# A change to a kernel

A Trainium2 kernel in Tile for eight cores. Each change is traced through the code before it is run; then its result is given, and at the end why.

## The inputs

From the reference program:

~~~python
D_MODEL = 1024
BATCH = 1
SEQ = 2048
DEPTH = 2
GRID_W = 64
CTX_LEN = 256
N_MIXERS = 2
N_A = (DEPTH + 1) // 2
N_B = DEPTH // 2
N_HEADS = 8
NOPE_DIM = 128
ROPE_DIM = 64
V_DIM = 128
Q_LORA = 384
KV_LORA = 256
ATTN_W = N_HEADS * V_DIM
MLA_IN = Q_LORA + KV_LORA + ROPE_DIM + ATTN_W
ROPE_BASE = 10000.0
Q_BLOCK = 128
CONV_W = D_MODEL
CONV_K = 31
CONV_PAD = CONV_K // 2
EPS = 1e-6
kernel_name = "hybrid_mla_conformer_prefix_dit"
_drawn_inputs = setup_float32
def setup_float32(seed: int = 0) -> dict:
    key = jax.random.key(0)
    ks = iter(jax.random.split(key, 32))
    f32 = jnp.float32
    def nrm(shape, scale):
        return jax.random.normal(next(ks), shape, f32) * scale
    d = D_MODEL
    return {
        "x": nrm((BATCH, SEQ, d), 1.0),
        "c": nrm((BATCH, d), 1.0),
        "ctx": nrm((BATCH, CTX_LEN, d), 1.0),
        "c_ctx": nrm((d,), 1.0),
        "w_mod": nrm((DEPTH, d, 3 * d), 0.3 * d ** -0.5),
        "b_mod": nrm((DEPTH, 3 * d), 0.01),
        "g_pre": 1.0 + nrm((DEPTH, d), 0.02),
        "g_post": 1.0 + nrm((DEPTH, d), 0.02),
        "mla_w_in": nrm((N_A, d, MLA_IN), d ** -0.5),
        "mla_g_q": 1.0 + nrm((N_A, Q_LORA), 0.02),
        "mla_w_uq": nrm((N_A, Q_LORA, N_HEADS * (NOPE_DIM + ROPE_DIM)), Q_LORA ** -0.5),
        "mla_g_kv": 1.0 + nrm((N_A, KV_LORA), 0.02),
        "mla_w_ukv": nrm((N_A, KV_LORA, N_HEADS * (NOPE_DIM + V_DIM)), KV_LORA ** -0.5),
        "mla_w_o": nrm((N_A, ATTN_W, d), ATTN_W ** -0.5),
        "cv_w_in": nrm((N_B, d, 3 * CONV_W), d ** -0.5),
        "cv_w_dw": nrm((N_B, CONV_K, 1, CONV_W), CONV_K ** -0.5),
        "cv_b_dw": nrm((N_B, CONV_W), 0.01),
        "cv_g_ln": 1.0 + nrm((N_B, CONV_W), 0.02),
        "cv_b_ln": nrm((N_B, CONV_W), 0.01),
        "cv_w_o": nrm((N_B, CONV_W, d), CONV_W ** -0.5),
    }
def setup_float32(seed=0):
    import zlib
    import numpy as np
    out = dict(_drawn_inputs(seed))
    spreads = {}
    factors = {'ctx': 5.01,
     'c_ctx': 3.106,
     'b_mod': 3.262,
     'g_pre': 8.0,
     'g_post': 8.0,
     'mla_g_q': 8.0,
     'mla_g_kv': 8.0,
     'cv_b_dw': 46.778,
     'cv_g_ln': 35.909,
     'cv_b_ln': 64.0}
    for name, (base, spread) in spreads.items():
        noise = np.random.default_rng([zlib.crc32(name.encode()), seed]).standard_normal(out[name].shape)
        drawn = base * np.exp(spread * noise) if base else spread * noise
        out[name] = __import__('jax').numpy.asarray(drawn.astype(out[name].dtype))
    for name, factor in factors.items():
        out[name] = (out[name] * factor).astype(out[name].dtype)
    return out
def setup_inputs():
    return {k: jnp.asarray(v).astype(jnp.bfloat16) for k, v in setup_float32(0).items()}
~~~

## The kernel

This version passes the check below. Parts that the changes do not touch are left out, as marked.

~~~python
import math
import numpy as np
import concourse.bass as bass
from concourse import mybir
ACT = mybir.ActivationFunctionType
ALU = mybir.AluOpType
AX = mybir.AxisListType
BF = mybir.dt.bfloat16
F16 = mybir.dt.float16
F32 = mybir.dt.float32
CORES = ("core_a", "core_b", "hbm")
GROUPS = [list(range(8))]
EPS = 1e-6
NT = 320
def input_shard_spec():
    return {
        "ctx": (None, CORES, None),
        "w_mod": (None, None, CORES),
        "b_mod": (None, CORES),
        "mla_w_uq": (None, None, CORES),
        "mla_w_ukv": (None, None, CORES),
# ... lines 22 to 33 left out
def kernel(tc, ins, outs):
# ... lines 35 to 40 left out
    mask_np = np.ones((8, 128, 32), np.float16)
# ... lines 42 to 46 left out
    tq_d = nc.inline_tensor(tq_np, name="ropeq")
    tk_d = nc.inline_tensor(tk_np, name="ropek")
    mask_d = nc.inline_tensor(mask_np, name="halomask")
    e_d = nc.inline_tensor(e_np, name="foldmat")
    i32_d = nc.inline_tensor(i32_np, name="eyestack")
    eye_d = nc.inline_tensor(eye_np, name="eye16")
    u_dram = nc.dram_tensor("u_scratch", [1024, 288], F16, kind="Internal")
    wd_dram = nc.dram_tensor("wd_scratch", [1024, 32], BF, kind="Internal")
    pool_cm = tc.sbuf_pool(name="sb", bufs=1)
    psum_cm = tc.psum_pool(name="ps", bufs=1)
    with pool_cm as sb, psum_cm as ps:
        cur = [0]
        def alloc(shape, dt, name, at=None):
            n = mybir.dt.size(dt)
            for s in shape[1:]:
                n *= s
            n = (n + 31) // 32 * 32
            if at is None:
                off = cur[0]
                cur[0] += n
            else:
                off = at[0]
                at[0] += n
            return sb.tile(shape, dt, name=name, offset=off)
        banks = [ps.tile([128, 512], F32, name=f"bank{i}") for i in range(8)]
        ident = alloc([128, 128], F16, "ident")
        identb = alloc([128, 128], BF, "identb")
        ones = alloc([128, 128], BF, "ones")
        emat = alloc([128, 128], F16, "emat")
        i32m = alloc([128, 32], F16, "i32m")
        maskt = alloc([128, 32], F16, "maskt")
        eps = alloc([128, 1], F32, "eps")
        vecs = alloc([128, 56], F32, "vecs")
        mall0 = alloc([128, 8, 6], F32, "mall0")
        mall1 = alloc([128, 8, 4], F32, "mall1")
        msend0 = alloc([128, 6], F32, "msend0")
        msend1 = alloc([128, 4], F32, "msend1")
        coef = alloc([128, 64], F32, "coef")
        gp1 = alloc([1, 1024], BF, "gp1")
        gg1bc = alloc([128, 1024], F16, "gg1bc")
        xT = alloc([128, 8, NT], BF, "xT")
        sg = alloc([128, 8, 288], F16, "sg")
        wo = alloc([128, 8, 1024], BF, "wo")
        cwo = alloc([128, 8, 1024], BF, "cwo")
        wc = alloc([128, 256, 32], F16, "wc")
        osend = alloc([128, 8, 288], F16, "osend")
        ot = alloc([128, 8, 288], F16, "ot")
        small = alloc([128, 64], F32, "small")
        r1 = [cur[0]]
        win = alloc([128, 8, 1728], BF, "win", r1)
        wm0 = alloc([128, 8, 384], BF, "wm0", r1)
        wm1 = alloc([128, 8, 384], BF, "wm1", r1)
        wkr = alloc([128, 8, 128], BF, "wkr", r1)
        r1_end = r1[0]
        r1b = [cur[0]]
        cwin = alloc([128, 8, 3072], BF, "cwin", r1b)
        r1_end = max(r1_end, r1b[0])
        r2_start = r1_end
        r2 = [r2_start]
        kvall = alloc([128, 3, 8, 288], F16, "kvall", r2)
        cqall = alloc([128, 3, 8, 256], F16, "cqall", r2)
# ... lines 108 to 115 stand in the diff
        csig = alloc([128, 2, 8], F32, "csig", r2f)
        bmt = alloc([1, 2, 384], BF, "bmt", r2f)
        rs0 = alloc([128, NT], F16, "rs0", r2f)
        lnt = alloc([128, NT], F32, "lnt", r2f)
        lsq = alloc([128, 5, 288], BF, "lsq", r2f)
        rsq = alloc([128, 2, 288], F16, "rsq", r2f)
        kvsend = alloc([128, 3, 288], F16, "kvsend", r2f)
        cqsend = alloc([128, 3, 256], F16, "cqsend", r2f)
        tk = alloc([128, 288], F16, "tk", r2f)
        abk = alloc([128, 288], F16, "abk", r2f)
        gsig = alloc([128, 2, 288], F16, "gsig", r2f)
        wd = alloc([32, 1024], BF, "wd", r2f)
        wdT = alloc([128, 8, 32], BF, "wdT", r2f)
        wv = alloc([128, 8, 4, 8], BF, "wv", r2f)
        r2a = [r2f[0]]
        uq = alloc([128, 3, 256], BF, "uq", r2a)
        ukv = alloc([128, 2, 256], BF, "ukv", r2a)
        qn = alloc([128, 2048], F16, "qn", r2a)
        qr = alloc([128, 2048], F16, "qr", r2a)
        kn = alloc([128, 2304], F16, "kn", r2a)
        v = alloc([128, 18, 129], F16, "v", r2a)
        r2b = [r2[0]]
        tq = alloc([128, 2048], F16, "tq", r2a)
        ab = alloc([128, 512], F16, "ab", r2b)
# ... lines 140 to 146 stand in the diff
        ysq = alloc([128, 8, 288], BF, "ysq", r2c)
        x1 = alloc([128, 8, 288], F16, "x1", r2c)
        h1 = alloc([128, 8, 288], F16, "h1", r2c)
        rsy = alloc([128, 288], F16, "rsy", r2c)
        rs1 = alloc([128, 288], F16, "rs1", r2c)
        lny = alloc([128, 288], F32, "lny", r2c)
        x1tok = alloc([128, 2, 1024], F16, "x1tok", r2c)
        usb = alloc([128, 8, 288], F16, "usb", r2c)
        usig = alloc([128, 2, 288], F16, "usig", r2c)
        ush = alloc([128, 2, 4, 264], F16, "ush", r2c)
        gs = alloc([128, 8, 256], F16, "gs", r2c)
        cT = alloc([128, 8, 256], F16, "cT", r2c)
        csq = alloc([128, 8, 256], BF, "csq", r2c)
        cTb = alloc([128, 8, 256], BF, "cTb", r2c)
        mu = alloc([128, 256], F32, "mu", r2c)
        mu16 = alloc([128, 256], F16, "mu16", r2c)
        var = alloc([128, 256], F32, "var", r2c)
        rl = alloc([128, 256], F16, "rl", r2c)
        zsig = alloc([128, 2, 256], F16, "zsig", r2c)
        z = alloc([128, 8, 256], F16, "z", r2c)
        yf = alloc([128, 2, 1024], F32, "yf", r2c)
# ... lines 168 to 405 stand in the diff
            yp = banks[m % 4][:, 0:288]
            for k in range(8):
                nc.tensor.matmul(yp, lhsT=wo[:, k, 128 * m:128 * m + 128], rhs=og[:, k, :], start=k == 0, stop=k == 7)
            nc.scalar.activation(ysq[:, m, :], yp, ACT.Square)
            nc.vector.tensor_scalar(yg[:, m, :], yp, gg0[:, m:m + 1], None, op0=ALU.mult)
            nc.tensor.matmul(sy, lhsT=ones[:], rhs=ysq[:, m, :], start=m == 0, stop=m == 7)
        rstd(rsy[:], sy, lny[:], 1024)
        nc.vector.tensor_tensor(yg[:], yg[:], rsy[:].unsqueeze(1).to_broadcast([128, 8, 288]), op=ALU.mult)
        nc.vector.tensor_tensor(x1[:], yg[:], xT[:, :, 0:288], op=ALU.add)
        s1 = banks[6][:, 0:288]
        for m in range(8):
            nc.scalar.activation(ysq[:, m, :], x1[:, m, :], ACT.Square)
            nc.tensor.matmul(s1, lhsT=ones[:], rhs=ysq[:, m, :], start=m == 0, stop=m == 7)
        rstd(rs1[:], s1, lny[:], 1024)
        m1 = mall1[:, :, 0:3]
        m1c = coef[:, 40:64]
        nc.vector.tensor_copy(m1c.rearrange("p (r i) -> p r i", i=3), m1)
        nc.vector.scalar_tensor_tensor(a1, m1c[:, 8:16], 1.0, G_PRE1, op0=ALU.add, op1=ALU.mult)
        nc.vector.tensor_tensor(og[:], x1[:], rs1[:].unsqueeze(1).to_broadcast([128, 8, 288]), op=ALU.mult)
        for k in range(8):
            nc.vector.tensor_scalar(h1[:, k, :], og[:, k, :], a1[:, k:k + 1], m1c[:, k:k + 1], op0=ALU.mult, op1=ALU.add)
        nc.vector.tensor_tensor(h1[:, :, 0:32], h1[:, :, 0:32], maskt[:].unsqueeze(1).to_broadcast([128, 8, 32]), op=ALU.mult)
        def conv(m):
# ... lines 429 to 433 left out
            cp = banks[6 + m % 2]
            for j in range(8):
                for g in range(4):
                    nc.tensor.matmul(cp[32 * g:32 * g + 32, 0:256], lhsT=wc[:, (m * 4 + g) * 8 + j, :], rhs=uu[:, g, j:j + 256], start=j == 0, stop=j == 7, tile_position=(0, 32 * g))
            nc.scalar.activation(cT[:, m, :], cp[:, 0:256], ACT.Identity, bias=B_DW[:, m:m + 1])
            nc.scalar.activation(csq[:, m, :], cp[:, 0:256], ACT.Square, bias=B_DW[:, m:m + 1])
        for m in range(8):
            b0 = banks[(m % 2) * 3][:, 0:288]
            b1 = banks[(m % 2) * 3 + 1][:, 0:288]
            b2 = banks[(m % 2) * 3 + 2][:, 0:256]
            for k in range(8):
                nc.tensor.matmul(b1, lhsT=cwin[:, k, 1024 + 128 * m:1152 + 128 * m], rhs=h1[:, k, :], start=k == 0, stop=k == 7)
            for k in range(8):
                nc.tensor.matmul(b0, lhsT=cwin[:, k, 128 * m:128 * m + 128], rhs=h1[:, k, :], start=k == 0, stop=k == 7)
            for k in range(8):
                nc.tensor.matmul(b2, lhsT=cwin[:, k, 2048 + 128 * m:2176 + 128 * m], rhs=h1[:, k, 32:288], start=k == 0, stop=k == 7)
            sgm = usig[:, m % 2, :]
            nc.scalar.activation(sgm, b1, ACT.Sigmoid)
            nc.vector.tensor_tensor(usb[:, m, 16:272], b0[:, 32:288], sgm[:, 32:288], op=ALU.mult)
            nc.vector.tensor_tensor(usb[:, m, 0:16], b0[:, 0:16], sgm[:, 0:16], op=ALU.mult)
            nc.vector.tensor_tensor(usb[:, m, 272:288], b0[:, 16:32], sgm[:, 16:32], op=ALU.mult)
            nc.scalar.activation(gs[:, m, :], b2, ACT.Sigmoid)
            nc.vector.tensor_tensor(gs[:, m, :], b2, gs[:, m, :], op=ALU.mult)
            conv(m)
        for t in range(2):
            tp = banks[t][:].bitcast(F16)
            for k in range(8):
                nc.tensor.transpose(tp[:, 128 * k:128 * k + 128], x1[:, k, 32 + 128 * t:160 + 128 * t], ident[:])
            nc.vector.tensor_copy(x1tok[:, t, :], tp)
        sm = banks[2][:, 0:256]
        s2 = banks[3][:, 0:256]
        for m in range(8):
            nc.tensor.matmul(sm, lhsT=ones[:], rhs=cT[:, m, :], start=m == 0, stop=m == 7)
        for m in range(8):
            nc.tensor.matmul(s2, lhsT=ones[:], rhs=csq[:, m, :], start=m == 0, stop=m == 7)
        nc.vector.tensor_scalar(mu[:], sm, 1.0 / 1024, None, op0=ALU.mult)
        nc.vector.tensor_copy(mu16[:], mu[:])
        nc.vector.tensor_tensor(var[:], mu[:], mu[:], op=ALU.mult)
        nc.vector.scalar_tensor_tensor(var[:], s2, 1.0 / 1024, var[:], op0=ALU.mult, op1=ALU.subtract)
        nc.vector.tensor_scalar(var[:], var[:], 0.0, None, op0=ALU.max)
        rstd(rl[:], var[:], mu[:], 1)
        nc.vector.tensor_tensor(cT[:], cT[:], mu16[:].unsqueeze(1).to_broadcast([128, 8, 256]), op=ALU.subtract)
        nc.vector.tensor_tensor(cT[:], cT[:], rl[:].unsqueeze(1).to_broadcast([128, 8, 256]), op=ALU.mult)
        for m in range(8):
            nc.vector.tensor_scalar(cTb[:, m, :], cT[:, m, :], G_LN[:, m:m + 1], B_LN[:, m:m + 1], op0=ALU.mult, op1=ALU.add)
            zs = zsig[:, m % 2, :]
            nc.scalar.activation(zs, cTb[:, m, :], ACT.Sigmoid)
            nc.vector.tensor_tensor(csq[:, m, :], cTb[:, m, :], zs, op=ALU.mult)
            nc.vector.tensor_tensor(cTb[:, m, :], csq[:, m, :], gs[:, m, :], op=ALU.mult)
        gcol = coef[:, 32:40]
        nc.vector.tensor_copy(gcol, m1c[:, 16:24])
        for k in range(8):
            dg = csq[:, k, 0:128]
            nc.vector.tensor_scalar(dg, identb[:], gcol[:, k:k + 1], None, op0=ALU.mult)
            nc.tensor.matmul(banks[(k // 4)][:, 128 * (k % 4):128 * (k % 4) + 128], lhsT=ones[:], rhs=dg, start=True, stop=True)
        for i in range(2):
            nc.vector.tensor_copy(gg1bc[:, 512 * i:512 * i + 512], banks[i][:])
        for i in range(2):
            nc.tensor.matmul(banks[4 + i][:], lhsT=ones[0:1, :], rhs=gp1[0:1, 512 * i:512 * i + 512], start=True, stop=True)
            nc.vector.tensor_tensor(gg1bc[:, 512 * i:512 * i + 512], banks[4 + i][:], gg1bc[:, 512 * i:512 * i + 512], op=ALU.mult)
        for t in range(2):
            for i in range(2):
                bk = banks[2 * t + i]
# ... lines 497 to 502 left out
            for i in range(2):
                bk = banks[2 * t + i]
# ... lines 505 to 509 left out
~~~

## The check

Each version is built for the chip and then run in the instruction-level simulator with its race detector on. The run must end, and the outputs must be finite and agree with the reference within bounds. A version can fail by a data race, a semaphore race, a deadlock, NaN or inf, wrong values, a read of memory that it has not written, or a refusal by the build. The simulator fills memory that was never written with NaN and refuses most reads of bytes that still belong to an earlier tile. Tile gives a tile its slot at its first write; tiles of one tag take their slots in the order in which the code first writes them, while other ready work may be reordered; a deadlock over slots is found when the kernel is built.

## Change 1, to the kernel above

~~~diff
--- before.py
+++ after.py
@@ -108,8 +108,7 @@
         r2f = [r2[0]]
         xin = alloc([128, 3, 1024], BF, "xin", r2f)
         vrow = alloc([56, 128], BF, "vrow", r2f)
-        xsq = alloc([128, 8, NT], BF, "xsq", r2f)
-        xn = alloc([128, 8, NT], F16, "xn", r2f)
+        xn = alloc([128, 3, 1024], F16, "xn", r2f)
         h = alloc([128, 8, NT], F16, "h", r2f)
         cvec = alloc([128, 2, 8], BF, "cvec", r2f)
         csil = alloc([128, 8, 2], F16, "csil", r2f)
@@ -140,7 +139,7 @@
         pt_ = [alloc([128, 2304], F16, f"p{i}", r2b) for i in range(2)]
         ptr = [alloc([128, 18, 128], F16, f"ptr{i}", r2b) for i in range(3)]
         on = [alloc([128, 128], F16, f"on{i}", r2b) for i in range(2)]
-        mx = [alloc([128, 8], F32, f"mx{i}", r2b) for i in range(2)]
+        mx = [alloc([128, 8], F32, f"mx{i}", r2b) for i in range(4)]
         r2c = [r2_start]
         og = alloc([128, 8, 288], F16, "og", r2c)
         yg = alloc([128, 8, 288], F16, "yg", r2c)
@@ -168,238 +167,297 @@
         outsb = alloc([128, 2, 1024], BF, "outsb", r2c)
         r2d = [r1[0] * 0 + cur[0]]
         every = alloc([128, 8, 2, 1024], BF, "every", r2d)
-        pid = nc.sync.partition_id()
-        xd = ins["x"][0]
-        nc.sync.dma_start(out=cvec[:, 0, :], in_=ins["c"][0].rearrange("(p k) -> p k", p=128))
-        nc.sync.dma_start(out=cvec[:, 1, :], in_=ins["c_ctx"].rearrange("(p k) -> p k", p=128))
-        nc.sync.dma_start(out=wm0[:], in_=ins["w_mod"][0].rearrange("(p k) n -> p k n", p=128))
-        nc.scalar.dma_start(out=bmt[:], in_=ins["b_mod"][:, :].unsqueeze(0))
-        nc.scalar.dma_start(out=ident[:], in_=eye_d[:, :])
-        nc.vector.tensor_copy(identb[:], ident[:])
-        nc.sync.dma_start(out=xin[:, 0:2, :], in_=xd[bass.ds(pid * 256, 256), :].rearrange("(t p) n -> p t n", p=128))
-        nc.sync.dma_start(out=xin[0:16, 2, :], in_=xd[bass.ds((pid * 256 + 2032) % 2048, 16), :])
-        nc.sync.dma_start(out=xin[16:32, 2, :], in_=xd[bass.ds((pid * 256 + 256) % 2048, 16), :])
-        nc.scalar.dma_start(out=xin[32:64, 2, :], in_=ins["ctx"][0])
-        w = ins["mla_w_in"][0].rearrange("(k p) n -> p k n", p=128)
-        nc.sync.dma_start(out=win[:, :, 0:704], in_=w[:, :, 0:704])
-        for i, ap in enumerate([ins["g_pre"][0], ins["g_pre"][1], ins["g_post"][0], ins["cv_b_dw"][0], ins["cv_g_ln"][0], ins["cv_b_ln"][0]]):
-            nc.scalar.dma_start(out=vrow[8 * i:8 * i + 8, :], in_=ap.rearrange("(k n) -> k n", n=128))
-        nc.scalar.dma_start(out=vrow[48:51, :], in_=ins["mla_g_q"][0].rearrange("(k n) -> k n", n=128))
-        nc.scalar.dma_start(out=vrow[51:53, :], in_=ins["mla_g_kv"][0].rearrange("(k n) -> k n", n=128))
-        nc.sync.dma_start(out=tk[:], in_=tk_d[bass.ds(pid, 1), :, :].rearrange("o p n -> p (o n)"))
-        nc.sync.dma_start(out=maskt[:], in_=mask_d[bass.ds(pid, 1), :, :].rearrange("o p n -> p (o n)"))
-        nc.sync.dma_start(out=emat[:], in_=e_d[:, :])
-        nc.sync.dma_start(out=win[:, :, 704:1728], in_=w[:, :, 704:1728])
-        nc.sync.dma_start(out=wm1[:], in_=ins["w_mod"][1].rearrange("(p k) n -> p k n", p=128))
-        nc.sync.dma_start(out=ukv[:], in_=ins["mla_w_ukv"][0].rearrange("(k p) n -> p k n", p=128))
-        nc.sync.dma_start(out=uq[:, :, 0:192], in_=ins["mla_w_uq"][0].rearrange("(k p) n -> p k n", p=128))
-        nc.sync.dma_start(out=tq[:], in_=tq_d[:, :])
-        nc.sync.dma_start(out=i32m[:], in_=i32_d[:, :])
-        nc.sync.dma_start(out=wd[0:31, :], in_=ins["cv_w_dw"][0, :, 0, :])
-        nc.sync.dma_start(out=gp1[:], in_=ins["g_post"][1:2, :])
-        nc.sync.dma_start(out=wo[:], in_=ins["mla_w_o"][0].rearrange("(k p) n -> p k n", p=128))
-        nc.sync.dma_start(out=cwo[:], in_=ins["cv_w_o"][0].rearrange("(k p) n -> p k n", p=128))
-        nc.vector.memset(ones[:], 1.0)
-        nc.vector.memset(eps[:], EPS)
-        nc.gpsimd.memset(v[:, :, 128:129], 1.0)
-        vps = banks[7][:].bitcast(BF)
-        nc.tensor.transpose(vps[:, 0:53], vrow[0:53, :], identb[0:53, 0:53])
-        nc.vector.tensor_copy(vecs[:, 0:53], vps[:, 0:53])
-        G_PRE0, G_PRE1, G_POST0, B_DW, G_LN, B_LN = (vecs[:, 8 * i:8 * i + 8] for i in range(6))
-        g_q = vecs[:, 48:51]
-        g_kv = vecs[:, 51:53]
-        nc.scalar.activation(csig[:], cvec[:], ACT.Sigmoid)
-        nc.vector.tensor_tensor(csil[:].rearrange("p k s -> p s k"), csig[:], cvec[:], op=ALU.mult)
-        mps = banks[6]
-        def modulation(l, wm, ns):
-            for i in range(3):
-                o = mps[:, i * 2:i * 2 + ns]
+        E_ = mybir.EngineType
+        order_cm = tc.manual_schedule(engines={E_.PE, E_.DVE, E_.Activation, E_.SP, E_.Pool})
+        with order_cm:
+            pid = nc.sync.partition_id()
+            xd = ins["x"][0]
+            nc.sync.dma_start(out=xin[:, 0, :], in_=xd[bass.ds(pid * 256, 128), :])
+            nc.sync.dma_start(out=xin[:, 1, :], in_=xd[bass.ds(pid * 256 + 128, 128), :])
+            nc.scalar.dma_start(out=cvec[:, 0, :], in_=ins["c"][0].rearrange("(p k) -> p k", p=128))
+            nc.scalar.dma_start(out=cvec[:, 1, :], in_=ins["c_ctx"].rearrange("(p k) -> p k", p=128))
+            nc.scalar.dma_start(out=xin[32:64, 2, :], in_=ins["ctx"][0])
+            nc.sync.dma_start(out=xin[0:16, 2, :], in_=xd[bass.ds((pid * 256 + 2032) % 2048, 16), :])
+            nc.sync.dma_start(out=xin[16:32, 2, :], in_=xd[bass.ds((pid * 256 + 256) % 2048, 16), :])
+            nc.scalar.dma_start(out=wm0[:], in_=ins["w_mod"][0].rearrange("(p k) n -> p k n", p=128))
+            nc.scalar.dma_start(out=ident[:], in_=eye_d[:, :])
+            nc.scalar.dma_start(out=bmt[:], in_=ins["b_mod"][:, :].unsqueeze(0))
+            nc.vector.memset(ones[:], 1.0)
+            nc.vector.memset(eps[:], EPS)
+            nc.vector.memset(small[:, 0:3], 1024.0)
+            nc.gpsimd.memset(v[:, :, 128:129], 1.0)
+            nc.gpsimd.memset(wdT[:], 0.0)
+            nc.gpsimd.memset(osend[:, 0, 0:16], 0.0)
+            nc.gpsimd.memset(osend[:, 7, 16:32], 0.0)
+            w = ins["mla_w_in"][0].rearrange("(k p) n -> p k n", p=128)
+            nc.sync.dma_start(out=vrow[0:8, :], in_=ins["g_pre"][0].rearrange("(k n) -> k n", n=128))
+            nc.sync.dma_start(out=win[:, :, 0:704], in_=w[:, :, 0:704])
+            for i, ap in enumerate([ins["g_pre"][1], ins["g_post"][0], ins["cv_b_dw"][0], ins["cv_g_ln"][0], ins["cv_b_ln"][0]]):
+                nc.sync.dma_start(out=vrow[8 * i + 8:8 * i + 16, :], in_=ap.rearrange("(k n) -> k n", n=128))
+            nc.sync.dma_start(out=vrow[48:51, :], in_=ins["mla_g_q"][0].rearrange("(k n) -> k n", n=128))
+            nc.sync.dma_start(out=vrow[51:53, :], in_=ins["mla_g_kv"][0].rearrange("(k n) -> k n", n=128))
+            nc.sync.dma_start(out=tk[:], in_=tk_d[bass.ds(pid, 1), :, :].rearrange("o p n -> p (o n)"))
+            nc.sync.dma_start(out=emat[:], in_=e_d[:, :])
+            nc.sync.dma_start(out=win[:, :, 704:1728], in_=w[:, :, 704:1728])
+            nc.sync.dma_start(out=uq[:, :, 0:192], in_=ins["mla_w_uq"][0].rearrange("(k p) n -> p k n", p=128))
+            nc.sync.dma_start(out=ukv[:], in_=ins["mla_w_ukv"][0].rearrange("(k p) n -> p k n", p=128))
+            nc.scalar.activation(csil[:].rearrange("p k s -> p s k"), cvec[:], ACT.Silu)
+            nc.scalar.preload_act_table_set("natural_log_exp_and_others")
+            mps = banks[7]
+            def modulation(l, wm, ns):
+                for i in range(3):
+                    o = mps[:, i * 2:i * 2 + ns]
+                    for k in range(8):
+                        nc.tensor.matmul(o, lhsT=wm[:, k, 128 * i:128 * i + 128], rhs=csil[:, k, 0:ns], start=k == 0, stop=False)
+                    nc.tensor.matmul(o, lhsT=bmt[0:1, l, 128 * i:128 * i + 128], rhs=ones[0:1, 0:ns], start=False, stop=True)
+            def gather(dst, src, pattern):
+                with tc.collective(replica_groups=GROUPS, shared_outs=[dst], sems=1) as cc:
+                    (recv,) = cc.sems
+                    inc = cc.remote_dma_broadcast_einops(dst, src, remote_sem=recv, repeat=pattern)
+                    cc.wait_inc(recv, inc, acquire=[dst])
+            def rstd(out, src, tmp, n):
+                nc.scalar.activation(tmp, src, ACT.Ln, bias=eps[0:tmp.shape[0], :], scale=1.0 / n)
+                nc.scalar.activation(out, tmp, ACT.Exp, scale=-0.5)
+            nc.scalar.activation(xn[:, 0, :].bitcast(BF), xin[:, 0, :], ACT.Square, accum_out=small[:, 0:1])
+            nc.vector.tensor_copy(identb[:], ident[:])
+            nc.vector.tensor_tensor_reduce(xn[:, 1, :].bitcast(BF), xin[:, 1, :], xin[:, 1, :], 1.0, 0.0, ALU.mult, ALU.add, small[:, 1:2])
+            nc.scalar.activation(xn[0:64, 2, :].bitcast(BF), xin[0:64, 2, :], ACT.Square, accum_out=small[0:64, 2:3])
+            rstd(small[:, 8:11], small[:, 0:3], small[:, 4:7], 1024)
+            for t in range(3):
+                np_ = 128 if t < 2 else 64
+                nc.vector.tensor_scalar(xn[0:np_, t, :], xin[0:np_, t, :], small[0:np_, 8 + t:9 + t], None, op0=ALU.mult)
+            modulation(0, wm0, 2)
+            nc.vector.tensor_copy(msend0[:], mps[:, 0:6])
+            gather(mall0[:], msend0[:], "R p f -> S p R f")
+            vps = banks[6][:].bitcast(BF)
+            nc.tensor.transpose(vps[:, 0:8], vrow[0:8, :], identb[0:8, 0:8])
+            nc.vector.tensor_copy(vecs[:, 0:8], vps[:, 0:8])
+            G_PRE0, G_PRE1, G_POST0, B_DW, G_LN, B_LN = (vecs[:, 8 * i:8 * i + 8] for i in range(6))
+            g_q = vecs[:, 48:51]
+            g_kv = vecs[:, 51:53]
+            m0 = mall0[:].rearrange("p r (i s) -> p (r i) s", s=2)
+            a_x, a_c, gg0, a1 = (coef[:, 8 * i:8 * i + 8] for i in range(4))
+            nc.vector.scalar_tensor_tensor(a_x, m0[:, 8:16, 0], 1.0, G_PRE0, op0=ALU.add, op1=ALU.mult)
+            nc.vector.scalar_tensor_tensor(a_c, m0[:, 8:16, 1], 1.0, G_PRE0, op0=ALU.add, op1=ALU.mult)
+            for k in range(8):
+                bk = banks[k % 4][:].bitcast(F16)
+                ks = slice(128 * k, 128 * k + 128)
+                nc.tensor.transpose(bk[:, 32:160], xn[:, 0, ks], ident[:])
+                nc.tensor.transpose(bk[:, 160:288], xn[:, 1, ks], ident[:])
+                nc.tensor.transpose(bk[:, 0:32], xn[0:32, 2, ks], ident[0:32, 0:32])
+                nc.tensor.transpose(bk[:, 288:320], xn[32:64, 2, ks], ident[32:64, 32:64])
+                nc.vector.tensor_scalar(h[:, k, 0:288], bk[:, 0:288], a_x[:, k:k + 1], m0[:, k, 0:1], op0=ALU.mult, op1=ALU.add)
+                nc.scalar.activation(h[:, k, 288:320], bk[:, 288:320], ACT.Identity, bias=m0[:, k, 1:2], scale=a_c[:, k:k + 1])
+            def rotate(eng, wt, s0, d0):
+                src = wt[:, :, s0:s0 + 64].rearrange("p k (a b i) -> p k a b i", a=2, b=2)
+                dst = wt[:, :, d0:d0 + 64].rearrange("p k (a b i) -> p k a b i", a=2, b=2)
+                return src, dst
+            nc.vector.tensor_copy(wkr[:, :, 0:64], win[:, :, 640:704])
+            src = win[:, :, 640:704].rearrange("p k (a b i) -> p k a b i", a=2, b=2)
+            dst = wkr[:, :, 64:128].rearrange("p k (a b i) -> p k a b i", a=2, b=2)
+            for b in range(2):
+                nc.vector.tensor_copy(dst[:, :, :, b, :], src[:, :, :, 1 - b, :])
+            kvps = [banks[4][:, 0:288], banks[5][:, 0:288]]
+            krps = banks[6][:, 0:288]
+            sk = banks[7][:, 0:288]
+            cqps = [banks[1][:, 0:256], banks[1][:, 256:512], banks[2][:, 0:256]]
+            for k in range(8):
+                for j in range(2):
+                    nc.tensor.matmul(kvps[j], lhsT=win[:, k, 384 + 128 * j:512 + 128 * j], rhs=h[:, k, 32:320], start=k == 0, stop=k == 7)
+            for j in range(2):
+                nc.scalar.activation(lsq[:, j, :], kvps[j], ACT.Square)
+            for k in range(8):
+                nc.tensor.matmul(krps, lhsT=wkr[:, k, :], rhs=h[:, k, 32:320], start=k == 0, stop=k == 7)
+            for j in range(2):
+                nc.tensor.matmul(sk, lhsT=ones[:], rhs=lsq[:, j, :], start=j == 0, stop=j == 1)
+            nc.vector.tensor_tensor(abk[:], krps, tk[:], op=ALU.mult)
+            rstd(rsq[:, 0, :], sk, lnt[:, 0:288], 256)
+            nc.tensor.transpose(vps[:, 608:661], vrow[0:53, :], identb[0:53, 0:53])
+            nc.vector.tensor_copy(vecs[:, 8:53], vps[:, 616:661])
+            for j in range(2):
+                nc.vector.scalar_tensor_tensor(kvsend[:, j, :], kvps[j], g_kv[:, j:j + 1], rsq[:, 0, :], op0=ALU.mult, op1=ALU.mult)
+            nc.tensor.matmul(banks[0][:, 0:288], lhsT=emat[:], rhs=abk[:], start=True, stop=True)
+            nc.scalar.copy(kvsend[:, 2, :], banks[0][:, 0:288])
+            gather(kvall[:], kvsend[:], "R p c f -> S p c R f")
+            for j in range(3):
                 for k in range(8):
-                    nc.tensor.matmul(o, lhsT=wm[:, k, 128 * i:128 * i + 128], rhs=csil[:, k, 0:ns], start=k == 0, stop=False)
-                nc.tensor.matmul(o, lhsT=bmt[0:1, l, 128 * i:128 * i + 128], rhs=ones[0:1, 0:ns], start=False, stop=True)
-        def gather(dst, src, pattern):
-            with tc.collective(replica_groups=GROUPS, shared_outs=[dst], sems=1) as cc:
-                (recv,) = cc.sems
-                inc = cc.remote_dma_broadcast_einops(dst, src, remote_sem=recv, repeat=pattern)
-                cc.wait_inc(recv, inc, acquire=[dst])
-        modulation(0, wm0, 2)
-        nc.vector.tensor_copy(msend0[:], mps[:, 0:6])
-        gather(mall0[:], msend0[:], "R p f -> S p R f")
-        xps = [banks[i][:].bitcast(BF) for i in range(3)]
-        for t in range(3):
-            np_ = 128 if t < 2 else 64
-            for k in range(8):
-                nc.tensor.transpose(xps[t][:, k * np_:(k + 1) * np_], xin[0:np_, t, 128 * k:128 * k + 128], identb[0:np_, 0:np_])
-            pv = xps[t][:, 0:8 * np_].rearrange("p (k n) -> p k n", k=8)
-            if t < 2:
-                nc.vector.tensor_copy(xT[:, :, 32 + 128 * t:160 + 128 * t], pv)
-            else:
-                nc.vector.tensor_copy(xT[:, :, 0:32], pv[:, :, 0:32])
-                nc.vector.tensor_copy(xT[:, :, 288:320], pv[:, :, 32:64])
-        ss = banks[3]
-        for k in range(8):
-            nc.scalar.activation(xsq[:, k, :], xT[:, k, :], ACT.Square)
-            nc.tensor.matmul(ss[:, 0:NT], lhsT=ones[:], rhs=xsq[:, k, :], start=k == 0, stop=k == 7)
-        def rstd(out, src, tmp, n):
-            nc.scalar.activation(tmp, src, ACT.Ln, bias=eps[:], scale=1.0 / n)
-            nc.scalar.activation(out, tmp, ACT.Exp, scale=-0.5)
-        rstd(rs0[:], ss[:, 0:NT], lnt[:], 1024)
-        nc.vector.tensor_tensor(xn[:], xT[:], rs0[:].unsqueeze(1).to_broadcast([128, 8, NT]), op=ALU.mult)
-        m0 = mall0[:].rearrange("p r (i s) -> p (r i) s", s=2)
-        a_x, a_c, gg0, a1 = (coef[:, 8 * i:8 * i + 8] for i in range(4))
-        nc.vector.scalar_tensor_tensor(a_x, m0[:, 8:16, 0], 1.0, G_PRE0, op0=ALU.add, op1=ALU.mult)
-        nc.vector.scalar_tensor_tensor(a_c, m0[:, 8:16, 1], 1.0, G_PRE0, op0=ALU.add, op1=ALU.mult)
-        nc.vector.tensor_tensor(gg0, m0[:, 16:24, 0], G_POST0, op=ALU.mult)
-        for k in range(8):
-            nc.vector.tensor_scalar(h[:, k, 0:288], xn[:, k, 0:288], a_x[:, k:k + 1], m0[:, k, 0:1], op0=ALU.mult, op1=ALU.add)
-            nc.vector.tensor_scalar(h[:, k, 288:320], xn[:, k, 288:320], a_c[:, k:k + 1], m0[:, k, 1:2], op0=ALU.mult, op1=ALU.add)
-        nc.gpsimd.tensor_copy(wkr[:, :, 0:64], win[:, :, 640:704])
-        src = win[:, :, 640:704].rearrange("p k (a b i) -> p k a b i", a=2, b=2)
-        dst = wkr[:, :, 64:128].rearrange("p k (a b i) -> p k a b i", a=2, b=2)
-        for b in range(2):
-            for a in range(2):
-                nc.gpsimd.tensor_copy(dst[:, :, a, b, :], src[:, :, a, 1 - b, :])
-        src = uq[:, :, 128:192].rearrange("p k (a b i) -> p k a b i", a=2, b=2)
-        dst = uq[:, :, 192:256].rearrange("p k (a b i) -> p k a b i", a=2, b=2)
-        for b in range(2):
-            for a in range(2):
-                nc.gpsimd.tensor_copy(dst[:, :, a, b, :], src[:, :, a, 1 - b, :])
-        kvps = [banks[4][:, 0:288], banks[5][:, 0:288]]
-        krps = banks[0][:, 0:288]
-        cqps = [banks[1][:, 0:256], banks[1][:, 256:512], banks[2][:, 0:256]]
-        for j in range(2):
-            for k in range(8):
-                nc.tensor.matmul(kvps[j], lhsT=win[:, k, 384 + 128 * j:512 + 128 * j], rhs=h[:, k, 32:320], start=k == 0, stop=k == 7)
-            nc.scalar.activation(lsq[:, j, :], kvps[j], ACT.Square)
-        for k in range(8):
-            nc.tensor.matmul(krps, lhsT=wkr[:, k, :], rhs=h[:, k, 32:320], start=k == 0, stop=k == 7)
-        nc.vector.tensor_tensor(abk[:], krps, tk[:], op=ALU.mult)
-        sk = banks[3][:, 0:288]
-        for j in range(2):
-            nc.tensor.matmul(sk, lhsT=ones[:], rhs=lsq[:, j, :], start=j == 0, stop=j == 1)
-        for j in range(3):
-            for k in range(8):
-                nc.tensor.matmul(cqps[j], lhsT=win[:, k, 128 * j:128 * j + 128], rhs=h[:, k, 32:288], start=k == 0, stop=k == 7)
-            nc.scalar.activation(lsq[:, 2 + j, 0:256], cqps[j], ACT.Square)
-        rstd(rsq[:, 0, :], sk, lnt[:, 0:288], 256)
-        for j in range(2):
-            nc.vector.scalar_tensor_tensor(kvsend[:, j, :], kvps[j], g_kv[:, j:j + 1], rsq[:, 0, :], op0=ALU.mult, op1=ALU.mult)
-        nc.tensor.matmul(banks[6][:, 0:288], lhsT=emat[:], rhs=abk[:], start=True, stop=True)
-        nc.vector.tensor_copy(kvsend[:, 2, :], banks[6][:, 0:288])
-        gather(kvall[:], kvsend[:], "R p c f -> S p c R f")
-        sq_ = banks[7][:, 0:256]
-        for j in range(3):
-            nc.tensor.matmul(sq_, lhsT=ones[:], rhs=lsq[:, 2 + j, 0:256], start=j == 0, stop=j == 2)
-        rstd(rsq[:, 1, 0:256], sq_, lnt[:, 0:256], 384)
-        for j in range(3):
-            nc.vector.scalar_tensor_tensor(cqsend[:, j, :], cqps[j], g_q[:, j:j + 1], rsq[:, 1, 0:256], op0=ALU.mult, op1=ALU.mult)
-        gather(cqall[:], cqsend[:], "R p c f -> S p c R f")
-        for m in range(8):
-            gp = banks[4 + m % 2][:, 0:288]
-            for k in range(8):
-                nc.tensor.matmul(gp, lhsT=win[:, k, 704 + 128 * m:832 + 128 * m], rhs=h[:, k, 0:288], start=k == 0, stop=k == 7)
-            nc.scalar.activation(gsig[:, m % 2, :], gp, ACT.Sigmoid)
-            nc.vector.tensor_tensor(sg[:, m, :], gp, gsig[:, m % 2, :], op=ALU.mult)
-        modulation(1, wm1, 1)
-        nc.vector.tensor_copy(msend1[:, 0:3], mps[:, 0:6].rearrange("p (i s) -> p i s", s=2)[:, :, 0])
-        nc.vector.memset(msend1[:, 3:4], 0.0)
-        gather(mall1[:], msend1[:], "R p f -> S p R f")
-        nc.gpsimd.memset(wdT[:], 0.0)
-        wps = banks[7][:].bitcast(BF)
-        for m in range(8):
-            nc.tensor.transpose(wps[:, m * 32:m * 32 + 31], wd[0:31, 128 * m:128 * m + 128], identb[0:31, 0:31])
-        nc.vector.tensor_copy(wdT[:, :, 0:31], wps[:, 0:256].rearrange("p (m t) -> p m t", t=32)[:, :, 0:31])
-        nc.sync.dma_start(out=wd_dram[:, :].rearrange("(m p) t -> p m t", p=128), in_=wdT[:])
-        for s in range(4):
-            for g in range(4):
-                nc.sync.dma_start(out=wv[32 * s:32 * s + 32, :, g, :], in_=wd_dram[:, 8 * s:8 * s + 8].rearrange("(m g c) j -> g c m j", g=4, c=32)[g])
-        nc.gpsimd.tensor_tensor(
-            wc[:],
-            i32m[:].unsqueeze(1).to_broadcast([128, 256, 32]),
-            wv[:].rearrange("p m g j -> p (m g j)").unsqueeze(2).to_broadcast([128, 256, 32]),
-            op=ALU.mult,
-        )
-        SC = 1.0 / math.sqrt(192.0)
-        kv_f = kvall[:].rearrange("p c r f -> p c (r f)")
-        cq_f = cqall[:].rearrange("p c r f -> p c (r f)")
-        kchunks = [(0, 512), (512, 512), (1024, 512), (1536, 512), (2048, 256)]
-        for i, (c0, n) in enumerate(kchunks):
-            bk = banks[i % 4][:, 0:n]
-            for c in range(2):
-                nc.tensor.matmul(bk, lhsT=ukv[:, c, 0:128], rhs=kv_f[:, c, c0:c0 + n], start=c == 0, stop=c == 1)
-            nc.scalar.copy(kn[:, c0:c0 + n], bk)
-        for i in range(5):
-            bk = banks[(i + 1) % 4]
-            nt_ = 4 if i < 4 else 2
-            for j in range(nt_):
-                t0 = (4 * i + j) * 128
+                    nc.tensor.matmul(cqps[j], lhsT=win[:, k, 128 * j:128 * j + 128], rhs=h[:, k, 32:288], start=k == 0, stop=k == 7)
+                nc.scalar.activation(lsq[:, 2 + j, 0:256], cqps[j], ACT.Square)
+            sq_ = banks[3][:, 0:256]
+            def gate_mm(m):
+                gp = banks[4 + m % 4][:, 0:288]
+                for k in range(8):
+                    nc.tensor.matmul(gp, lhsT=win[:, k, 704 + 128 * m:832 + 128 * m], rhs=h[:, k, 0:288], start=k == 0, stop=k == 7)
+                return gp
+            def gate_act(m):
+                nc.scalar.activation(sg[:, m, :], banks[4 + m % 4][:, 0:288], ACT.Silu)
+            gate_mm(0)
+            for j in range(3):
+                nc.tensor.matmul(sq_, lhsT=ones[:], rhs=lsq[:, 2 + j, 0:256], start=j == 0, stop=j == 2)
+            rstd(rsq[:, 1, 0:256], sq_, lnt[:, 0:256], 384)
+            for j in range(3):
+                nc.vector.scalar_tensor_tensor(cqsend[:, j, :], cqps[j], g_q[:, j:j + 1], rsq[:, 1, 0:256], op0=ALU.mult, op1=ALU.mult)
+            src = uq[:, :, 128:192].rearrange("p k (a b i) -> p k a b i", a=2, b=2)
+            dst = uq[:, :, 192:256].rearrange("p k (a b i) -> p k a b i", a=2, b=2)
+            gather(cqall[:], cqsend[:], "R p c f -> S p c R f")
+            gate_memsets = [wm1[0:1, 0, 0:1], wo[0:1, 0, 0:1], tq[0:1, 0:1]]
+            for ap in gate_memsets:
+                nc.gpsimd.memset(ap, 0.0)
+            for b in range(2):
+                nc.vector.tensor_copy(dst[:, :, :, b, :], src[:, :, :, 1 - b, :])
+            nc.sync.dma_start(out=tq[:], in_=tq_d[:, :])
+            nc.sync.dma_start(out=wm1[:], in_=ins["w_mod"][1].rearrange("(p k) n -> p k n", p=128))
+            nc.sync.dma_start(out=wo[:], in_=ins["mla_w_o"][0].rearrange("(k p) n -> p k n", p=128))
+            nc.sync.dma_start(out=i32m[:], in_=i32_d[:, :])
+            nc.sync.dma_start(out=wd[0:31, :], in_=ins["cv_w_dw"][0, :, 0, :])
+            nc.sync.dma_start(out=gp1[:], in_=ins["g_post"][1:2, :])
+            nc.sync.dma_start(out=maskt[:], in_=mask_d[bass.ds(pid, 1), :, :].rearrange("o p n -> p (o n)"))
+            for m in range(1, 4):
+                gate_mm(m)
+                gate_act(m - 1)
+            for m in range(4, 8):
+                gate_mm(m)
+                gate_act(m - 1)
+            gate_act(7)
+            nc.scalar.preload_act_table_set("natural_log_exp_and_others")
+            for t in range(3):
+                np_ = 128 if t < 2 else 32
+                xb = banks[t][:].bitcast(BF)
+                for k in range(8):
+                    nc.tensor.transpose(xb[:, k * np_:(k + 1) * np_], xin[0:np_, t, 128 * k:128 * k + 128], identb[0:np_, 0:np_])
+                pv = xb[:, 0:8 * np_].rearrange("p (k n) -> p k n", k=8)
+                if t < 2:
+                    nc.vector.tensor_copy(xT[:, :, 32 + 128 * t:160 + 128 * t], pv)
+                else:
+                    nc.vector.tensor_copy(xT[:, :, 0:32], pv)
+            nc.vector.tensor_tensor(gg0, m0[:, 16:24, 0], G_POST0, op=ALU.mult)
+            SC = 1.0 / math.sqrt(192.0)
+            kv_f = kvall[:].rearrange("p c r f -> p c (r f)")
+            cq_f = cqall[:].rearrange("p c r f -> p c (r f)")
+            kchunks = [(0, 512), (512, 512), (1024, 512), (1536, 512), (2048, 256)]
+            for i, (c0, n) in enumerate(kchunks):
+                bk = banks[i % 4][:, 0:n]
                 for c in range(2):
-                    nc.tensor.matmul(bk[:, 128 * j:128 * j + 128], lhsT=kv_f[:, c, t0:t0 + 128], rhs=ukv[:, c, 128:256], start=c == 0, stop=c == 1)
-            nc.vector.tensor_copy(v[:, 4 * i:4 * i + nt_, 0:128], bk[:, 0:128 * nt_].rearrange("p (t n) -> p t n", n=128))
-        for i in range(4):
-            c0 = 512 * i
-            bk = banks[4 + i % 2]
-            for c in range(3):
-                nc.tensor.matmul(bk[:], lhsT=uq[:, c, 128:256], rhs=cq_f[:, c, c0:c0 + 512], start=c == 0, stop=c == 2)
-            nc.vector.tensor_tensor(ab[:], bk[:], tq[:, c0:c0 + 512], op=ALU.mult)
-            bk2 = banks[6 + i % 2]
-            nc.tensor.matmul(bk2[:], lhsT=emat[:], rhs=ab[:], start=True, stop=True)
-            nc.vector.tensor_scalar(qr[:, c0:c0 + 512], bk2[:], SC, 0.0, op0=ALU.mult, op1=ALU.add)
-            bk3 = banks[i % 4]
-            for c in range(3):
-                nc.tensor.matmul(bk3[:], lhsT=uq[:, c, 0:128], rhs=cq_f[:, c, c0:c0 + 512], start=c == 0, stop=c == 2)
-            nc.scalar.activation(qn[:, c0:c0 + 512], bk3[:], ACT.Copy, scale=SC)
-        kr = kv_f[:, 2, :]
-        cw = ins["cv_w_in"][0].rearrange("(k p) n -> p k n", p=128)
-        for i in range(3):
-            nc.scalar.dma_start(out=cwin[:, :, 1024 * i:1024 * i + 1024], in_=cw[:, :, 1024 * i:1024 * i + 1024])
-        order = [2 * s for s in range(8)] + [2 * s + 1 for s in range(8)]
-        ring = [0]
-        obank = banks[7]
-        def scores(i):
-            qt = order[i] * 128
-            use = []
-            for _ in kchunks:
-                use.append(banks[ring[0] % 7])
+                    nc.tensor.matmul(bk, lhsT=ukv[:, c, 0:128], rhs=kv_f[:, c, c0:c0 + n], start=c == 0, stop=c == 1)
+                nc.scalar.copy(kn[:, c0:c0 + n], bk)
+            for i in range(5):
+                bk = banks[4 + i % 4]
+                nt_ = 4 if i < 4 else 2
+                for j in range(nt_):
+                    t0 = (4 * i + j) * 128
+                    for c in range(2):
+                        nc.tensor.matmul(bk[:, 128 * j:128 * j + 128], lhsT=kv_f[:, c, t0:t0 + 128], rhs=ukv[:, c, 128:256], start=c == 0, stop=c == 1)
+                nc.vector.tensor_copy(v[:, 4 * i:4 * i + nt_, 0:128], bk[:, 0:128 * nt_].rearrange("p (t n) -> p t n", n=128))
+            nc.vector.tensor_scalar(tq[:], tq[:], SC, None, op0=ALU.mult)
+            def queries(i, bks):
+                c0 = 512 * i
+                for c in range(3):
+                    nc.tensor.matmul(bks[0][:], lhsT=uq[:, c, 0:128], rhs=cq_f[:, c, c0:c0 + 512], start=c == 0, stop=c == 2)
+                nc.scalar.activation(qn[:, c0:c0 + 512], bks[0][:], ACT.Copy, scale=SC)
+                for c in range(3):
+                    nc.tensor.matmul(bks[1][:], lhsT=uq[:, c, 128:256], rhs=cq_f[:, c, c0:c0 + 512], start=c == 0, stop=c == 2)
+                nc.vector.tensor_tensor(qr[:, c0:c0 + 512], bks[1][:], tq[:, c0:c0 + 512], op=ALU.mult)
+            for i in range(4):
+                queries(i, [banks[2 * i % 8], banks[(2 * i + 1) % 8]])
+            kr = kv_f[:, 2, :]
+            modulation(1, wm1, 1)
+            nc.vector.tensor_copy(msend1[:, 0:3], mps[:, 0:6].rearrange("p (i s) -> p i s", s=2)[:, :, 0])
+            nc.vector.memset(msend1[:, 3:4], 0.0)
+            wps = banks[6][:].bitcast(BF)
+            for m in range(8):
+                nc.tensor.transpose(wps[:, m * 32:m * 32 + 31], wd[0:31, 128 * m:128 * m + 128], identb[0:31, 0:31])
+            nc.vector.tensor_copy(wdT[:, :, 0:31], wps[:, 0:256].rearrange("p (m t) -> p m t", t=32)[:, :, 0:31])
+            nc.gpsimd.dma_start(out=wd_dram[:, :].rearrange("(m p) t -> p m t", p=128), in_=wdT[:])
+            for s in range(4):
+                for g in range(4):
+                    nc.gpsimd.dma_start(out=wv[32 * s:32 * s + 32, :, g, :], in_=wd_dram[:, 8 * s:8 * s + 8].rearrange("(m g c) j -> g c m j", g=4, c=32)[g])
+            nc.gpsimd.tensor_tensor(
+                wc[:],
+                i32m[:].unsqueeze(1).to_broadcast([128, 256, 32]),
+                wv[:].rearrange("p m g j -> p (m g j)").unsqueeze(2).to_broadcast([128, 256, 32]),
+                op=ALU.mult,
+            )
+            cw = ins["cv_w_in"][0].rearrange("(k p) n -> p k n", p=128)
+            obank = banks[7]
+            otp = obank[:].bitcast(F16)[:, 512:640]
+            ring = [0]
+            def chunk(i, j, use):
+                c0, n = kchunks[j]
+                bk = banks[ring[0] % 7]
                 ring[0] += 1
-            for (c0, n), bk in zip(kchunks, use):
-                nc.tensor.matmul(bk[:, 0:n], lhsT=qn[:, qt:qt + 128], rhs=kn[:, c0:c0 + n], start=True, stop=False)
-            for j, ((c0, n), bk) in enumerate(zip(kchunks, use)):
-                p0 = 64 * (j % 2)
-                nc.tensor.matmul(bk[:, 0:n], lhsT=qr[p0:p0 + 64, qt:qt + 128], rhs=kr[p0:p0 + 64, c0:c0 + n], start=False, stop=True)
-            m = mx[i % 2]
-            p = pt_[i % 2]
-            for j, ((c0, n), bk) in enumerate(zip(kchunks, use)):
-                nc.vector.reduce_max(m[:, j:j + 1], bk[:, 0:n], axis=AX.X)
-            nc.vector.tensor_reduce(m[:, 5:6], m[:, 0:5], AX.X, ALU.max, negate=True)
-            for (c0, n), bk in zip(kchunks, use):
-                nc.scalar.activation(p[:, c0:c0 + n], bk[:, 0:n], ACT.Exp, bias=m[:, 5:6])
-            nc.sync.dma_start_transpose(out=ptr[i % 3][:], in_=p[:])
-        def values(i):
-            t = order[i]
-            pt = ptr[i % 3]
-            for c in range(18):
-                nc.tensor.matmul(obank[:, 0:129], lhsT=pt[:, c, :], rhs=v[:, c, :], start=c == 0, stop=c == 17)
-            m = mx[i % 2]
-            nc.vector.reciprocal(m[:, 6:7], obank[:, 128:129])
-            nc.vector.tensor_scalar(on[i % 2][:], obank[:, 0:128], m[:, 6:7], None, op0=ALU.mult)
-            otp = obank[:].bitcast(F16)[:, 512:640]
-            nc.tensor.transpose(otp, on[i % 2][:], ident[:])
-            nc.vector.tensor_copy(osend[:, t // 2, 32 + 128 * (t % 2):160 + 128 * (t % 2)], otp)
-        for i in range(16):
-            scores(i)
-            if i >= 2:
-                values(i - 2)
-        values(14)
-        values(15)
-        nc.gpsimd.tensor_copy(osend[:, 1:8, 0:16], osend[:, 0:7, 272:288])
-        nc.gpsimd.tensor_copy(osend[:, 0:7, 16:32], osend[:, 1:8, 32:48])
-        nc.gpsimd.memset(osend[:, 0, 0:16], 0.0)
-        nc.gpsimd.memset(osend[:, 7, 16:32], 0.0)
-        with tc.collective(replica_groups=GROUPS, shared_outs=[ot[:]], sems=1) as cc:
-            (recv,) = cc.sems
-            inc = cc.remote_dma_broadcast_einops(ot[:], osend[:], remote_sem=recv, rearrange="R p S f -> S p R f")
-            cc.wait_inc(recv, inc, acquire=[ot[:]])
+                use.append(bk)
+                qs = slice(128 * i, 128 * i + 128)
+                nc.tensor.matmul(bk[:, 0:n], lhsT=qn[:, qs], rhs=kn[:, c0:c0 + n], start=True, stop=False)
+                nc.tensor.matmul(bk[:, 0:n], lhsT=qr[:, qs], rhs=kr[:, c0:c0 + n], start=False, stop=True)
+                nc.vector.reduce_max(mx[i % 4][:, j:j + 1], bk[:, 0:n], axis=AX.X)
+            def values(i, c_lo, c_hi):
+                pt = ptr[i % 3]
+                for c in range(c_lo, c_hi):
+                    nc.tensor.matmul(obank[:, 0:129], lhsT=pt[:, c, :], rhs=v[:, c, :], start=c == 0, stop=c == 17)
+                if c_hi == 18:
+                    m = mx[i % 4]
+                    nc.vector.reciprocal(m[:, 6:7], obank[:, 128:129])
+                    nc.vector.tensor_scalar(on[i % 2][:], obank[:, 0:128], m[:, 6:7], None, op0=ALU.mult)
+            def turn(t):
+                nc.tensor.transpose(otp, on[t % 2][:], ident[:])
+                r, o = t // 2, 32 + 128 * (t % 2)
+                nc.vector.tensor_copy(osend[:, r, o:o + 128], otp)
+                if t % 2 == 1 and r < 7:
+                    nc.gpsimd.tensor_copy(osend[:, r + 1, 0:16], osend[:, r, 272:288])
+                if t % 2 == 0 and r > 0:
+                    nc.gpsimd.tensor_copy(osend[:, r - 1, 16:32], osend[:, r, 32:48])
+            def head(i):
+                use = []
+                chunk(i, 0, use)
+                chunk(i, 1, use)
+                if i >= 4:
+                    turn(i - 4)
+                if i >= 3:
+                    values(i - 3, 0, 9)
+                chunk(i, 2, use)
+                if i >= 3:
+                    values(i - 3, 9, 18)
+                chunk(i, 3, use)
+                chunk(i, 4, use)
+                m = mx[i % 4]
+                nc.vector.tensor_reduce(m[:, 5:6], m[:, 0:5], AX.X, ALU.max, negate=True)
+                return use
+            def softmax(i, use):
+                p = pt_[i % 2]
+                for (c0, n), bk in zip(kchunks, use):
+                    nc.scalar.activation(p[:, c0:c0 + n], bk[:, 0:n], ACT.Exp, bias=mx[i % 4][:, 5:6])
+                if i < 15:
+                    nc.sync.dma_start_transpose(out=ptr[i % 3][:], in_=p[:])
+                    nc.sync.dma_start(out=cwin[:, i // 2, 1536 * (i % 2):1536 * (i % 2) + 1536], in_=cw[:, i // 2, 1536 * (i % 2):1536 * (i % 2) + 1536])
+            for i in range(16):
+                softmax(i, head(i))
+            nc.sync.dma_start(out=cwin[:, 7, 1536:3072], in_=cw[:, 7, 1536:3072])
+            nc.sync.dma_start(out=cwo[:], in_=ins["cv_w_o"][0].rearrange("(k p) n -> p k n", p=128))
+            def flip(j):
+                c0, n = kchunks[j]
+                bk = banks[ring[0] % 7][:].bitcast(F16)
+                ring[0] += 1
+                for c in range(n // 128):
+                    nc.tensor.transpose(bk[:, 128 * c:128 * c + 128], pt_[1][:, c0 + 128 * c:c0 + 128 * c + 128], ident[:])
+                nc.vector.tensor_copy(ptr[15 % 3][:, c0 // 128:(c0 + n) // 128, :], bk[:, 0:n].rearrange("p (c q) -> p c q", q=128))
+            turn(12)
+            values(13, 0, 18)
+            flip(0)
+            flip(1)
+            turn(13)
+            flip(2)
+            flip(3)
+            flip(4)
+            values(14, 0, 18)
+            turn(14)
+            values(15, 0, 18)
+            turn(15)
+        with tc.collective(replica_groups=GROUPS, shared_outs=[ot[:], mall1[:]], sems=2) as cc:
+            ra, rb = cc.sems
+            ia = cc.remote_dma_broadcast_einops(ot[:], osend[:], remote_sem=ra, rearrange="R p S f -> S p R f")
+            ib = cc.remote_dma_broadcast_einops(mall1[:], msend1[:], remote_sem=rb, repeat="R p f -> S p R f")
+            cc.wait_inc(ra, ia, acquire=[ot[:]])
+            cc.wait_inc(rb, ib, acquire=[mall1[:]])
         nc.vector.tensor_tensor(og[:], ot[:], sg[:], op=ALU.mult)
         sy = banks[7][:, 0:288]
         for m in range(8):
~~~

### Trace

1. Hunks in order.
- Tile list, first: `xsq` goes; `xn` changes from [128,8,320] to [128,3,1024] F16. The r2f region changes by -5120 + 1024 = -4096 bytes.
- Tile list, second: `mx` goes from 2 to 4 buffers in r2b.
- Body: a manual order on five engines; norm statistics in token layout (`small`, `xn`); transposes of `xn` into banks 0-3 to form `h`; `vps` in bank 6, `mps` in bank 7; gates in banks 4-7 with Silu; delayed loads of `tq`, `wm1`, `wo`; `qr` left unfolded with K = 128; natural query order, `values` split and `turn` separate; tail `flip`; halo copies per turn; `cwin` in 16 pieces; the `mall1` send joined to the `ot` send with two semaphores.

2. Aliased bytes. r2f runs xin 0-6144, vrow to 6400, xn to 12544, h to 17664, cvec/csil/csig to 17792, bmt to 19328, rs0 to 19968, lnt to 21248, lsq to 24128, rsq to 25280, then kvsend through wv to 33920. r2b runs ab 0-1024, pt_ to 10240, ptr to 24064, on to 24576, mx to 24704. Is a covered tile read after its cover is first written? xin's last read is the xT transposes, before `softmax(0)`. h ends at `gate_mm(7)`; csil and bmt end at `modulation(1, wm1, 1)`, before `head(0)`; rsq ends at `cqsend`. wd, wdT and wv lie above 24704. `cwin` covers win, wm0, wm1 and wkr, first written in `softmax(0)`, after `modulation(1, ...)`. All close, and every first write follows the earlier readers in program order, so no slot cycle appears.

3. Statistics. Column 2 of `small` is written only on rows 0-63, yet `rstd` reads 128 rows. `nc.vector.memset(small[:, 0:3], 1024.0)` fills the rest. Squares land in `xn` as BF scratch and are overwritten by `tensor_scalar`; for t = 2 only rows 0-63 are used, and the transposes read 0-31 and 32-63. Closed.

4. `vecs`. The first transpose gives columns 0:8 from vrow 0:8. The later one puts 53 columns at 608, and `vps[:, 616:661]` goes to 8:53, an exact match. `krps` occupies bytes 0-1152 of bank 6; column 608 starts at byte 1216. `g_kv` is filled before `kvsend`. Closed.

5. The transposes for `h`, k = 0, bank 0. Two K = 128 transposes fill columns 32:160 and 160:288. Then:
`nc.tensor.transpose(bk[:, 0:32], xn[0:32, 2, ks], ident[0:32, 0:32])`
`nc.tensor.transpose(bk[:, 288:320], xn[32:64, 2, ks], ident[32:64, 32:64])`
The identity block is a true diagonal block, so the values are right. But the operands start at partitions 0 and 32 with K = 32, so these occupy row tiles 0 and 1. Both outputs cover all 128 PSUM partitions of the same bank. Is anything ordering them?

6. Test of step 5. Both are on TensorE, so no semaphore separates them; manual order gives queue order only. The Trainium skill (PSUM page) states that different row tiles cannot access one PSUM bank at the same time, that software must synchronize them, and that two TensorE writes from different row tiles of one tiling mode into one bank × quadrant raise the collision error at four or more fp32 columns per matmul. The skill's TensorE page says matmuls on distinct row groups run concurrently, starting about 4 ns apart, and end in order. In-order ends do not separate overlapping writes. Disjoint columns do not help, since the conflict is by bank × quadrant. No other TensorE instruction lies between the two. The same pair repeats for k = 1 (bank 1), k = 4 (bank 0) and k = 7 (bank 3). The measured case is a matmul; for a 2-byte transpose the skill gives no separate collision measurement, but a transpose is a matmul in transpose mode. This suspicion stays open as a PSUM bank conflict. The K = 128 transposes before it are not of the small ones' tiling mode, so they are a different case.

7. Was this present before? The old code transposed `xin[0:64, 2]` as one K = 64 operand at row 0. Its `qr[p0:p0+64]` row tiles at 0 and 64 went to different banks. The hazard is new.

8. Projection banks. kvps in 4 and 5, krps 6, sk 7, cqps 1, 1, 2, sq_ 3. The second cqps group in bank 1 starts after the first has finished, so clearing bits loses nothing. Gates: `gate_mm(4)` reuses bank 4 after `gate_act(0)`, `gate_mm(7)` bank 7 after `gate_act(3)`; all eight `sg` rows are written. Closed.

9. Rotary scores. `qr` holds both unfolded halves times `tq`, and `tq` is pre-scaled by SC. `kr` was formerly read at either half, so its rows are duplicated; K = 128 gives (a + b)·k, the former folded product. `qn` keeps SC. Closed.

10. Attention ring. Head 0 uses banks 0-4, head 1 uses 5, 6, 0, 1, 2; bank 0 is reused after softmax 0's Exp. Head 7 starts at ring 35, bank 0; head 15 starts at 75, bank 5. In bank 7, `turn(i - 4)` precedes `values(i - 3, 0, 9)`, and no transpose falls between its halves, so the accumulation bits survive. `mx[i % 4]` serves `values(i)` in head i+3 and is rewritten in head i+4. `ptr[i % 3]` is read in head i+3 before `softmax(i + 3)` writes it. Closed.

11. Tail. Heads complete values 0-12 and turns 0-11; the tail does 13-15 and 12-15. `flip` reads `pt_[1]`, which is i = 15, and writes `ptr[0]`, last read by `values(12)`. Its five pieces start at ring 80 (banks 3, 4, 5, 6, 0) and fill all 18 chunks. Closed.

12. Halos and sends. The odd-turn copy fills r+1 columns 0:16; the even-turn copy fills r-1 columns 16:32; the edges are zeroed early. `cwin` gets pieces 0-14 in the loop and 15 afterwards. `xT` columns 288:320 are unwritten, but the printed readers use 0:288. `mall1` is acquired on its own semaphore before its first read. The delayed loads follow the Pool memsets as tracked overwrites. Closed.

13. Weighing. Dataflow, aliasing and cross-core order close. The one open fault is step 6: adjacent K = 32 transposes from row tiles 0 and 1 into one bank, met early, on every k, with nothing ordering them. The forecast is a PSUM bank conflict; the doubt is whether the simulator's race detector models TensorE row tiles against each other.

Verdict before the run: it fails with a data race (chance of passing: 46 in 100).

### Result

The version failed with a data race.

~~~text
concourse.bass_interp.WorkerRaceCondition: Worker process crashed during simulation: 1 (exit code 1), 2 (exit code 1), 3 (exit code 1), 4 (exit code 1), 5 (exit code 1), 6 (exit code 1), 7 (exit code 1), 8 (exit code 1)
Worker 1 raised bass_rust.PsumBankConflict: PSUM bank conflict (core 0): PE WRITE(bank0_100) and the earlier PE WRITE(bank0_100) both use PSUM bank 0, partitions 0-31, and nothing orders them: the earlier instruction is PE instruction #62 and engine PE is only synchronized with PE instructions through #0. PSUM collision: two Tensor Engine matmuls from different row tiles (stationary operands at SBUF partitions 0 and 32, tiling mode 32x128) write the same PSUM bank quadrant (partitions 0-127 and 0-127) without ordering. The PE array runs different row tiles of one tiling mode concurrently; on t [cut]
Prior Instruction I-287 :  PE Matmult out=[dt.float16@bank0_100_set:[[1024, 128], [1, 32]]] in=[dt.float16@ident_108_set:[[128, 32], [1, 32]], dt.float16@xn_140_set+2048:[[3072, 32], [1, 128]]] start_tensor_calc=True stop_tensor_calc=True is_transpose=True tile_size=(32, 128) tile_position=(0, 0) ldweights=False  layer=timed_kernel
Current Instruction I-288 :  PE Matmult out=[dt.float16@bank0_100_set+288:[[1024, 128], [1, 32]]] in=[dt.float16@ident_108_set+4128:[[128, 32], [1, 32]], dt.float16@xn_140_set+100352:[[3072, 32], [1, 128]]] start_tensor_calc=True stop_tensor_calc=True is_transpose=True tile_size=(32, 128) tile_position=(32, 0) ldweights=False  update:S[PE_88]+=4 layer=timed_kernel
Prior Instruction Traceback:
File "kernel.py", line 247, in kernel
nc.tensor.transpose(bk[:, 0:32], xn[0:32, 2, ks], ident[0:32, 0:32])
~~~

## Trying a fix

Step 6 found this: I-287 (row tile 0, columns 0:32) and I-288 (row tile 32, `+288`) both write bank0 in tiling mode 32x128, unordered. The message is cut. The repair here separates their banks for every k; banks 4 and 5 are idle until `kvps`.

~~~diff
--- before.py
+++ after.py
@@ -246,7 +246,8 @@
                 nc.tensor.transpose(bk[:, 160:288], xn[:, 1, ks], ident[:])
                 nc.tensor.transpose(bk[:, 0:32], xn[0:32, 2, ks], ident[0:32, 0:32])
-                nc.tensor.transpose(bk[:, 288:320], xn[32:64, 2, ks], ident[32:64, 32:64])
+                cb = banks[4 + k % 2][:].bitcast(F16)
+                nc.tensor.transpose(cb[:, 0:32], xn[32:64, 2, ks], ident[32:64, 32:64])
                 nc.vector.tensor_scalar(h[:, k, 0:288], bk[:, 0:288], a_x[:, k:k + 1], m0[:, k, 0:1], op0=ALU.mult, op1=ALU.add)
-                nc.scalar.activation(h[:, k, 288:320], bk[:, 288:320], ACT.Identity, bias=m0[:, k, 1:2], scale=a_c[:, k:k + 1])
+                nc.scalar.activation(h[:, k, 288:320], cb[:, 0:32], ACT.Identity, bias=m0[:, k, 1:2], scale=a_c[:, k:k + 1])
             def rotate(eng, wt, s0, d0):
                 src = wt[:, :, s0:s0 + 64].rearrange("p k (a b i) -> p k a b i", a=2, b=2)
~~~

Row tile 32 now writes only banks 4 and 5, row tile 0 only banks 0-3. Each reuse of bank 4 or 5, including `kvps`, waits for the activation that reads the previous block. No bytes or operations are added, and bank 6 and 7 users are untouched. The run stopped very early, so a later fault in the manual order, the attention ring or the final collective may still be hidden; the trace closes those, which favours a pass. Chance of passing: 76 in 100.

The patched version passed the check.

The pass confirms step 6: separate banks for the two row tiles satisfy the detector; it was not run on a chip. The patch cures the fault: the concurrent writes no longer share a bank, and no wait is put between the two tiles. It gives up nothing that the change set out to do, though `banks[4]` and `banks[5]` are now occupied before `kvps`. In the forecast, "row tile 0 only banks 0-3" holds within this loop; the `vps` transpose of `vrow[0:8, :]` writes bank 6 from row tile 0.

## Why change 1 failed

The deciding rule is in the message and in the Trainium skill's PSUM page: different row tiles of one tiling mode may not write one bank quadrant without ordering. Before the change, one operand from partition 0 carried both 32-row blocks, so a single row tile wrote them.

A chip is likely exposed too: that page measured error 1004 for row-tile matmul writes at four or more fp32 columns. These 2-byte transposes fill 16 words each, and that they collide in the same way is inferred.

The trace in hindsight. The forecast was right. Step 6 decided it, building on step 5. Step 13's doubt, "whether the simulator's race detector models TensorE row tiles against each other", is settled: it does. The patched version's pass bears out step 13's view that this was the one open fault.

Step 12's "`cwin` gets pieces 0-14 in the loop and 15 afterwards" holds: `if i < 15` gives 15 pieces and `cwin[:, 7, 1536:3072]` the sixteenth. Step 2's r2f and r2b offsets, the ring starts 35 and 75 of step 10 and 80 of step 11, and step 1's -4096 byte change also hold.

To carry over. When a change splits a transpose or matmul into operands that start at different 32-partition rows, check that different row tiles of one tiling mode do not write the same PSUM bank and quadrant without a wait or an explicit drain between them, since disjoint columns and TensorE queue order do not separate them.
